# A change to a kernel

A Trainium2 kernel in raw Bass. Each change is traced through the code before it is run; then its result is given, and at the end why.

## The inputs

From the reference program:

~~~python
D_MODEL = 1024
BATCH = 1
SEQ = 512
DEPTH = 1
HG_HEADS = 8
HG_DK = 128
HG_DV = D_MODEL // HG_HEADS
HG_KW = HG_HEADS * HG_DK
HG_VW = HG_HEADS * HG_DV
CHUNK = 64
CV_WIDTH = D_MODEL
CV_GROUPS = 8
CONV_K = 3
PROJ_WIDTHS = (HG_KW, HG_KW, HG_VW, HG_VW, CV_WIDTH, CV_WIDTH, CV_WIDTH, D_MODEL, D_MODEL)
PROJ_W = sum(PROJ_WIDTHS)
SPLIT_IDX = tuple(int(v) for v in np.cumsum(PROJ_WIDTHS)[:-1])
N_KEYS = 128
N_EXPERTS = N_KEYS * N_KEYS
PK_HEADS = 8
PK_DKEY = 256
PK_HALF = PK_DKEY // 2
PK_TOPK = 16
PEER_BLOCK = 128
PLE_DIM = 256
LN_EPS = 1e-5
RMS_EPS = 1e-6
ALPHA = (2.0 * DEPTH) ** 0.25
BETA = (8.0 * DEPTH) ** -0.25
kernel_name = "hybrid_hgrn2_shortconv_peer_deepnorm"
_drawn_inputs = setup_inputs
def setup_inputs(seed: int = 0) -> dict:
    key = jax.random.key(seed)
    ks = jax.random.split(key, 20)
    f32 = jnp.float32
    nrm = lambda k, shape, s: jax.random.normal(k, shape, f32) * s
    return {
        "x": nrm(ks[0], (BATCH, SEQ, D_MODEL), 1.0),
        "p": nrm(ks[1], (DEPTH, BATCH, SEQ, PLE_DIM), 1.0),
        "w_in": nrm(ks[2], (DEPTH, D_MODEL, PROJ_W), D_MODEL ** -0.5),
        "lb_param": nrm(ks[3], (DEPTH + 1, HG_KW), 0.5),
        "hg_norm_g": 1.0 + nrm(ks[4], (DEPTH, HG_VW), 0.02),
        "conv_w": nrm(ks[5], (DEPTH, CONV_K, CV_WIDTH), CONV_K ** -0.5),
        "conv_b": nrm(ks[6], (DEPTH, CV_WIDTH), 0.02),
        "w_branch_a": nrm(ks[7], (DEPTH, HG_VW, D_MODEL), BETA * HG_VW ** -0.5),
        "w_branch_b": nrm(ks[8], (DEPTH, CV_WIDTH, D_MODEL), BETA * CV_WIDTH ** -0.5),
        "w_out": nrm(ks[9], (DEPTH, D_MODEL, D_MODEL), BETA * D_MODEL ** -0.5),
        "ln1_g": 1.0 + nrm(ks[10], (DEPTH, D_MODEL), 0.02),
        "ln1_b": nrm(ks[11], (DEPTH, D_MODEL), 0.02),
        "pk_w_q": nrm(ks[12], (DEPTH, D_MODEL, PK_HEADS * PK_DKEY), D_MODEL ** -0.5),
        "pk_sub_keys": nrm(ks[13], (DEPTH, PK_HEADS, 2, N_KEYS, PK_HALF), PK_HALF ** -0.5),
        "pk_u": nrm(ks[14], (DEPTH, N_EXPERTS, D_MODEL), D_MODEL ** -0.5),
        "pk_v": nrm(ks[15], (DEPTH, N_EXPERTS, D_MODEL), BETA),
        "ln2_g": 1.0 + nrm(ks[16], (DEPTH, D_MODEL), 0.02),
        "ln2_b": nrm(ks[17], (DEPTH, D_MODEL), 0.02),
        "ple_w_gate": nrm(ks[18], (DEPTH, D_MODEL, D_MODEL), D_MODEL ** -0.5),
        "ple_w_proj": nrm(ks[19], (DEPTH, PLE_DIM, D_MODEL), PLE_DIM ** -0.5),
    }
def setup_inputs(seed=0):
    import zlib
    import numpy as np
    out = dict(_drawn_inputs(seed))
    spreads = {}
    factors = {'hg_norm_g': 5.348, 'conv_b': 4.018, 'ln2_g': 3.176, 'ln2_b': 3.194}
    for name, (base, spread) in spreads.items():
        noise = np.random.default_rng([zlib.crc32(name.encode()), seed]).standard_normal(out[name].shape)
        drawn = base * np.exp(spread * noise) if base else spread * noise
        out[name] = __import__('jax').numpy.asarray(drawn.astype(out[name].dtype))
    for name, factor in factors.items():
        out[name] = (out[name] * factor).astype(out[name].dtype)
    return out
~~~

## The kernel

This version passes the check below. Parts that the changes do not touch are left out, as marked.

~~~python
from contextlib import ExitStack
import concourse.bass as bass
import numpy as np
from concourse import mybir
P = 128
F32 = mybir.dt.float32
F32R = mybir.dt.float32r
U32 = mybir.dt.uint32
ALU = mybir.AluOpType
# ... lines 10 to 16 stand in the diff
    KT = D // P
    HEADS = 8
    CH = 64
    PKH = sub_keys_t.shape[1] // 2
    NK = sub_keys_t.shape[2]
    TOPK = 16
    ALPHA = 2.0 ** 0.25
    LN_EPS, RMS_EPS = 1e-5, 1e-6
    PLE = p_t.shape[2] * P
    UV, DR = 6, 4
    ITEMS = TB * PKH
    BLOCK_ROWS = TOPK * PKH
    ROWS = TOPK * ITEMS
    PIECES = [(0, 1), (1, TB)]
    xf = x.rearrange("a (b p) d -> p (a b) d", p=P)
    ctx = ExitStack()
    with ctx:
        K = 1024
        at = nc.sbuf_base + (-nc.sbuf_base) % 64
        def place(name, shape, dt, offset):
            return nc.alloc_sbuf_tensor_at(name, [P] + shape, dt, offset=offset)
# ... lines 38 to 44 left out
        o_misc = o_conv + 2 * (SEQ - P + 8) * 4
# ... lines 46 to 49 left out
        oT = place("oT", [KT, SEQ], F32, o_mix)
        ycT = place("ycT", [KT, SEQ], F32, o_mix + 16 * K)
        gaT = place("gaT", [KT, SEQ], F32, o_mix + 32 * K)
        gbT = place("gbT", [KT, SEQ], F32, o_mix + 48 * K)
        xTh = place("xTh", [KT, SEQ], F32R, o_xt)
        xTl = place("xTl", [KT, SEQ], F32R, o_xt + 16 * K)
        xT = place("xT", [KT, SEQ], F32, o_xt + 16 * K)
        raw = place("raw", [4, KT, CW], F32, o_raw)
        raw_w = place("raw_w", [2, KT, CW], F32, o_w)
        def slot(i):
            return raw[:, i] if i < 4 else raw_w[:, i - 4]
# ... lines 61 to 63 left out
        def scratch(name, shape, offset, dt=F32):
            return place(name, shape, dt, offset)
        e_pos = scratch("e_pos", [2, SEQ], o_mix + 32 * K)
        qe = scratch("qe", [2, SEQ], o_mix + 36 * K)
        ke = scratch("ke", [2, SEQ], o_mix + 40 * K)
        og_silu = scratch("og_silu", [2, SEQ], o_mix + 48 * K)
        vT_sb = scratch("vT_sb", [SEQ], o_mix + 52 * K)
# ... lines 71 to 73 left out
        o_sq = scratch("o_sq", [SEQ], o_mix + 62 * K)
        z0 = o_ring
        sg_pos = scratch("sg_pos", [SEQ], z0)
        sg_neg = scratch("sg_neg", [SEQ], z0 + 2 * K)
        log_f = scratch("log_f", [SEQ], z0 + 4 * K)
        bcum = scratch("bcum", [SEQ], z0 + 6 * K)
        held = scratch("held", [P], z0 + 8 * K)
        e_neg = scratch("e_neg", [SEQ], z0 + 10 * K)
        sg_og = scratch("sg_og", [SEQ], z0 + 12 * K)
        chunk_mask = scratch("chunk_mask", [SEQ], z0 + 14 * K)
        rms_ln = scratch("rms_ln", [SEQ], z0 + 16 * K)
        rms_r = scratch("rms_r", [SEQ], z0 + 18 * K)
# ... lines 86 to 97 left out
        ch_tok = scratch("ch_tok", [HW], z0 + 41 * K)
        u_tok = scratch("u_tok", [HW], z0 + 43 * K)
        cb_tok = scratch("cb_tok", [HW], z0 + 45 * K)
        u_pad = scratch("u_pad", [2, SEQ - P + 2], o_conv)
        x_raw = scratch("x_raw", [KT, SEQ], o_mix + 16 * K)
        misc = [o_misc]
        def small(name, shape, dt=F32):
            t = place(name, shape, dt, misc[0])
            misc[0] += -(-int(np.prod(shape)) * 4 // 32) * 32
            return t
        ident = small("ident", [P])
        NV = 2 * HEADS + HEADS + 3 * KT + KT
        vecs = small("vecs", [NV])
        lb_m = small("lb_m", [HEADS])
        lb_e = small("lb_e", [2, HEADS])
        lb = small("lb", [HEADS])
        one_lb = small("one_lb", [HEADS])
        mid = small("mid", [2, TB])
        e_mid = small("e_mid", [2, TB])
        lb0, lb1 = vecs[:, 0:HEADS], vecs[:, HEADS:2 * HEADS]
# ... lines 118 to 123 stand in the diff
        ln2 = [ln2_gain[:], ln2_bias[:]]
        pT = place("pT", [PLE // P, P], F32, o_mix + 19 * K)
        x2 = place("x2", [D], F32, o_mix + 20 * K)
        x2T = place("x2T", [KT, P], F32, o_mix + 24 * K)
        gate = place("gate", [D], F32, o_mix + 28 * K)
        w_gate = place("w_gate", [KT, D], F32, o_mix + 32 * K)
        acc = oT[:, :, 0:P]
        x1T0 = ycT[:, :, 0:P]
        w_ple = place("w_ple", [PLE // P, D], F32, o_raw + 16 * K)
        carry = small("carry", [KT, 2])
        cand = small("cand", [TOPK * TOPK])
        hot = small("hot", [TOPK * TOPK])
        best = small("best", [2, TOPK])
        best_i = small("best_i", [2, TOPK], U32)
        top = small("top", [TOPK])
        pos = small("pos", [TOPK], U32)
        pos_hi, pos_lo = small("pos_hi", [TOPK], U32), small("pos_lo", [TOPK], U32)
        sel = small("sel", [2, TOPK])
        idx = small("idx", [2, TOPK], U32)
        top_e = small("top_e", [TOPK])
        e_sum, e_rec = small("e_sum", [1]), small("e_rec", [1])
        weight = small("weight", [2, TOPK])
        dots = small("dots", [2 * TOPK])
        gelu = small("gelu", [4])
        coef = small("coef", [8])
        iota16 = small("iota16", [TOPK])
        diag = small("diag", [DR, P])
        stats = small("stats", [2, 6])
        mean_var = small("mean_var", [2])
        rstd = small("rstd", [2])
        eps_rms = small("eps_rms", [1])
        eps_ln = small("eps_ln", [2])
        psum = ctx.enter_context(nc.psum_tensor("psum", [P, 8, 512], F32))
        B = [psum[:, i, :] for i in range(8)]
        x_cur = psum[:, 2:4, :].rearrange("p a d -> p (a d)")
        def sem(name):
            return ctx.enter_context(nc.semaphore(name))
# ... lines 161 to 166 stand in the diff
        raw_in = [sem(f"raw_in{i}") for i in range(6)]
        consts = sem("consts")
        lb_step = sem("lb_step")
        xt_in = [sem(f"xt_in{k}") for k in range(KT // 2)]
        xh_done, xl_done = sem("xh_done"), sem("xl_done")
        hi_done, lo_done, unit_done = sem("hi_done"), sem("lo_done"), sem("unit_done")
        f_sig, lnf_done, cum_done = sem("f_sig"), sem("lnf_done"), sem("cum_done")
        mid_done, dif_done = sem("mid_done"), sem("dif_done")
        ep_done, en_done, em_done = sem("ep_done"), sem("en_done"), sem("em_done")
        qe_done, ke_done = sem("qe_done"), sem("ke_done")
        vT_done, sgo_done, ogs_done = sem("vT_done"), sem("sgo_done"), sem("ogs_done")
        vtr_done, ktr_done, a_done = sem("vtr_done"), sem("ktr_done"), sem("a_done")
        vtok_done, ktok_done, att_done = sem("vtok_done"), sem("ktok_done"), sem("att_done")
        ds_done, st_done, o_done = sem("ds_done"), sem("st_done"), sem("o_done")
        sq_done, rms_done, rln_done, rr_done = sem("sq_done"), sem("rms_done"), sem("rln_done"), sem("rr_done")
        on_done, oT_done = sem("on_done"), sem("oT_done")
        pad_done = sem("pad_done")
        cv_step = [sem(f"cv_step{i}") for i in range(2)]
        stored = sem("stored")
        t_done = sem("t_done")
# ... lines 187 to 190 left out
        ln_step, ln_var, ln_root, ln_rec = sem("ln_step"), sem("ln_var"), sem("ln_root"), sem("ln_rec")
        x1_done = sem("x1_done")
        x1_cur = sem("x1_cur")
        row_in = [sem(f"row_in{i}") for i in range(UV)]
        dot_done, gelu_done, coef_done = sem("dot_done"), sem("gelu_done"), sem("coef_done")
        diag_done, v_used, v_half = sem("diag_done"), sem("v_used"), sem("v_half")
        tk, exp_done, idx_done = sem("tk"), sem("exp_done"), sem("idx_done")
        rec_done, weight_done = sem("rec_done"), sem("weight_done")
        acc_step = sem("acc_step")
        acc_out = sem("acc_out")
        gate_in, ple_in, ln2_in, p_in = sem("gate_in"), sem("ple_in"), sem("ln2_in"), sem("p_in")
        x2_step, x2_var, x2_root, x2_rec = sem("x2_step"), sem("x2_var"), sem("x2_root"), sem("x2_rec")
        x2_done = sem("x2_done")
        x2_tr, x2T_done = sem("x2_tr"), sem("x2T_done")
        g_mm, g_sig, p_mm, fin_step, x3_done = sem("g_mm"), sem("g_sig"), sem("p_mm"), sem("fin_step"), sem("x3_done")
        block = ctx.enter_context(nc.Block())
        TK, TK_DIFF = 25, 17
        STEPS = 15
        def search_rows(i):
# ... lines 210 to 216 stand in the diff
        UNIT_MM = KT
# ... lines 218 to 231 stand in the diff
        SEARCH = [(i, search_rows(i)) for i in range(1, ITEMS)]
        def shared(r):
            b, k = divmod(r, BLOCK_ROWS)
# ... lines 235 to 241 stand in the diff
        SHARED = [r for r in range(ROWS) if shared(r)]
        SHARED_LAG = 1
        JOBS_FIRST = OUT_ROW[-1]
        ACC_ROW = [BLOCK_ROWS * b + t for b, t in enumerate((BLOCK_ROWS - 2, 118, 44, 44))]
        def shared_to(b):
            return len([q for q in SHARED if q < BLOCK_ROWS * (b + 1)])
        def v_count(r):
            return r + 1 - len([q for q in SHARED if q <= r])
        def v_reader(r):
            if r in SHARED:
                return acc_step, SHARED.index(r) + 1
            return v_used, v_count(r)
        def row_loads(r):
            return 16 * (r // UV + 1)
        FIN_TURN = 5
        FIN_GATE = [8 + n for n in range(2 * KT)]
        FIN_P = [FIN_GATE[-1] + 2 + n for n in range(4)]
        P_BANK = (6, 4)
        LAST_PARTS = [(0, 512), (512, 768), (768, 1024)]
        LAST_BANK = (6, 7, 2)
        CONSTS = 12
        STATES = 2 * TB - 3
        wait_regs = {}
        def wait_apart(eng, semaphore, value):
            if not isinstance(value, int):
                if eng not in wait_regs:
                    wait_regs[eng] = eng.alloc_register("wait_value")
                eng.reg_mov(wait_regs[eng], value)
                value = wait_regs[eng]
                eng.wait_ge(consts, CONSTS)
            eng.wait_ge(semaphore, value)
        Q, FZ, IV, OG, CB, CC, CHH, GA, GB = range(9)
        A_UNITS = 4 * HEADS
        def unit_a(h, j):
            return 4 * h + j
        Z_PARTS = [(CHH, 0), (CC, 0), (CB, 0), (CHH, 1), (CC, 1), (CB, 1), (GA, 0), (GA, 1), (GB, 0), (GB, 1)]
        Z_BANK = [0, 1, 2, 0, 1, 2, 0, 1, 2, 0]
        LOADS = [(("a", hp, j), j) for hp in range(HEADS // 2) for j in range(4)]
        LOADS += [(("z", m, i), 2 * (m % 2) + i) for m in range(len(Z_PARTS)) for i in range(2)]
        LOADS += [(("branch0", n, i), 2 * (n % 2) + i) for n in range(4) for i in range(2)]
        LOADS += [(("out0", 0, i), 4 + i) for i in range(2)]
# ... lines 283 to 289 stand in the diff
        SLOT = dict(LOADS)
        def loaded(*name):
            names = [n for n, slot in LOADS if slot == SLOT[name]]
            return raw_in[SLOT[name]], 16 * (names.index(name) + 1)
        def blocks(pc):
            return range(*PIECES[pc])
        USES, BANK = [], []
        def use(bk, *name):
            USES.append(name)
            BANK.append(bk)
        for m in range(len(Z_PARTS)):
            if m == 5:
                use(3, "ut", 0)
                use(6, "cbt", 0)
            if m == 7:
                use(7, "ut", 1)
            if m == 8:
                use(4, "cbt", 1)
            use(Z_BANK[m], "z", m)
        use(5, "branch0", 0)
# ... lines 310 to 317 left out
        for n in range(EARLY):
            use(UNIT_BANK[n % 4], "unit", n)
        for kh in range(2):
            use(6 + kh, "turn", 0, 0, kh)
        for h in range(4):
            for i in range(4):
                use(6 + i % 2, "query", 0, h, i)
        for r in range(UNIT_END[-1] + 1):
            for h in range(4, PKH):
                for i in range(4):
                    if r == QUERY0_ROW[h] + 2 * (i // 2):
                        use(6 + i % 2, "query", 0, h, i)
            for n in range(len(UNITS)):
                if r == UNIT_END[n]:
                    use(UNIT_BANK[n % 4], "unit", n)
# ... lines 333 to 337 left out
        for h in range(PKH):
            for i in range(4):
                use(4 + i % 2, "query", 1, h, i)
        USE = {name: n for n, name in enumerate(USES)}
        def by_vector_engine(u):
            if u[0] == "z":
                return Z_PARTS[u[1]][0] == CC
            if u[0] == "unit":
                return UNITS[u[1]][0] in (CC, CB)
            return u[0] in ("ut", "cbt", "branch0", "out0", "merge", "out")
        def bank(r):
            return BANK[r]
# ... lines 350 to 356 left out
        def last_in(bk):
            return max(r for r in range(len(USES)) if bank(r) == bk)
        def chunk_end(m):
            if m < 8:
                return USE["merge", 1, m // 2, 2 * (m % 2) + 1] + 1
            return USE["out", 1, m - 8, TB - 1] + 1
        @block.sync
        def _(sp):
            def load(j, hp):
                src = w_a[j, bass.ds(hp, 1)].rearrange("a p h k n -> p (a h) k n")
                sp.dma_start(raw_a[:, j], src).then_inc(raw_in[j], 16)
            sp.dma_start(vecs[:], vec_cols).then_inc(vecs_in, 16)
            sp.dma_start(raw_a[:, 0, 0], w_a[0, 0, :, 0]).then_inc(first_in[0], 16)
            for k in range(KT // 2):
                sp.dma_start(x_raw[:, 2 * k:2 * k + 2, :], x_t[:, 2 * k:2 * k + 2, :]).then_inc(xt_in[k], 16)
            for j in range(1, 4):
                sp.dma_start(raw_a[:, j, 0], w_a[j, 0, :, 0]).then_inc(first_in[j], 16)
            for j in range(4):
                sp.dma_start(raw_a[:, j, 1], w_a[j, 0, :, 1]).then_inc(raw_in[j], 16)
            sp.dma_start(x0_sb[:], xf[:, 0, :]).then_inc(x_in[0], 16)
            with sp.Fori(1, HEADS // 2) as hp:
                for j in range(4):
                    wait_apart(sp, lo_done, 8 * hp - 8 + 5 + j)
                    load(j, hp)
            def fetch(src, *name):
                sp.dma_start(slot(SLOT[name]), src).then_inc(raw_in[SLOT[name]], 16)
            for m, (sect, q) in enumerate(Z_PARTS):
                for i in range(2):
                    if m < 2:
                        sp.wait_ge(lo_done, unit_a(HEADS - 1, 2 * m + i) + 1)
                    else:
                        sp.wait_ge(zl_done, ZQ * (m - 1))
                    fetch(w_in[sect - CB, 2 * q + i], "z", m, i)
            def fetch_pair(src, *name):
                for i in range(2):
                    fetch(src[i], *name, i)
# ... lines 393 to 398 stand in the diff
            fetch_pair(w_out[0:2], "out0", 0)
# ... lines 400 to 405 stand in the diff
            sp.wait_ge(t_done, USE["branch0", 2] + 1)
            unit_fetch(0)
            unit_fetch(1)
            sp.wait_ge(oT_done, HEADS)
            for i, g in enumerate((ln1_g, ln1_b)):
                sp.dma_start(ln1[i], g[0].partition_broadcast(P).rearrange("p (k t) -> p k t", t=P)).then_inc(ln1_in, 16)
            sp.wait_ge(t_done, USE["branch0", 3] + 1)
            fetch_pair(w_out[2:4], "out0", 1)
            sp.wait_ge(t_done, USE["out0", 0] + 1)
            fetch(pk_w_q[0], "query", 0, 0)
            fetch(pk_w_q[1], "query", 0, 1)
# ... lines 417 to 429 stand in the diff
            def first_parts(n):
                if n < TB:
# ... lines 432 to 449 stand in the diff
                else:
                    sp.wait_ge(t_done, chunk_end(m - 3))
                fetch(src, *name)
            for m in range(8):
                tail_fetch(m, (w_branch_a, w_branch_b)[m % 2][m // 2], "merge", m)
            for c in range(4):
                tail_fetch(8 + c, w_out[c], "out", c)
            def query_fetch(h):
                if h < 2:
                    sp.wait_ge(t_done, chunk_end(9 + h))
                else:
                    sp.wait_ge(t_done, USE["query", 1, h - 2, 1] + 1)
                fetch(pk_w_q[h], "query", 1, h)
            ov = out.rearrange("a (b p) d -> p (a b) d", p=P)
            def store(b):
                sp.wait_ge(x3_done, b + 1)
                sp.dma_start(ov[:, b, :], x2[:]).then_inc(stored, 16)
            def load_p(b):
                sp.dma_start(pT[:], p_t[b]).then_inc(p_in, 16)
            query_fetch(0)
# ... lines 470 to 520 left out
        def _(act):
            def hi(n, s, kind_slot, half, loads):
# ... lines 523 to 528 left out
                nc.scalar.activation(w_hi[:, s], raw_a[:, kind_slot, half],
                                     ACT.Copy).then_inc(hi_done, 1)
            def rms_tail(h):
                act.wait_ge(rms_done, h + 1)
                if not (isinstance(h, int) and h < 1):
                    act.wait_ge(oT_done, h)
# ... lines 535 to 587 left out
            def zh(n):
                m, kq = divmod(n, ZQ)
                if kq == 0:
                    for i in range(2):
                        act.wait_ge(*loaded("z", m, i))
# ... lines 593 to 599 left out
            def z_out(m):
                sect, q = Z_PARTS[m]
                r = USE["z", m]
                act.wait_ge(t_done, r + 1)
                if sect in (GA, GB):
                    act.wait_ge(oT_done, HEADS)
                    dst, f = (ga_tok if sect == GA else gb_tok)[:, q * HW:(q + 1) * HW], ACT.Sigmoid
                elif sect == CHH:
# ... lines 608 to 614 left out
                nc.scalar.activation(dst, B[bank(r)][:], f).then_inc(t_act, 1)
# ... lines 616 to 657 left out
            def mix_out(kh):
                r = USE["mixt", kh]
                act.wait_ge(t_done, r + 1)
                nc.scalar.activation(mixT[:, 4 * kh:4 * kh + 4, :].rearrange("p k t -> p (k t)"), B[bank(r)][:],
                                     ACT.Copy).then_inc(t_act, 1)
            def unit_out(n):
                sect, c = UNITS[n]
                r = USE["unit", n]
                act.wait_ge(t_done, r + 1)
                src = B[bank(r)][:, 0:SEQ - P]
                if sect == CHH:
# ... lines 669 to 672 left out
                else:
                    t = gaT if sect == GA else gbT
                    nc.scalar.activation(t[:, c, P:], src, ACT.Tanh, scale=0.5).then_inc(t_act, 1)
            def turn_out(pc, b):
                for kh in range(2):
# ... lines 678 to 680 left out
                    nc.scalar.activation(dst, B[bank(r)][:].rearrange("p (k t) -> p k t", t=P), ACT.Copy).then_inc(t_act, 1)
            def query_out(pc, h, parts=range(4)):
                bs = blocks(pc)
                n = P * len(bs)
                for i in parts:
                    r = USE["query", pc, h, i]
                    act.wait_ge(t_done, r + 1)
                    src = B[bank(r)][:, 0:n]
                    o = qhT[pc][:, i, 0:n] if i < 2 else scores[:, i - 2, h, bs[0] * P:bs[0] * P + n]
# ... lines 690 to 723 left out
            def tail_row(r):
                for h in range(4, PKH):
# ... lines 726 to 729 left out
                for n in range(len(UNITS)):
                    if n >= EARLY and r == UNIT_END[n] + 1 and not by_vector_engine(("unit", n)):
                        unit_out(n)
                for b in range(1, TB):
                    if r == NORM_ROW[b] + 1:
                        root_of(b, ln_var, ln_root, True)
                    if r == TURN_ROW[b] + 1:
                        turn_out(1, b)
                for h in range(PKH):
                    for a in range(2):
                        if r == QUERY_ROW[h][KT * a + KT - 1] + 1:
                            query_out(1, h, [a])
                    if r == SCORE_ROW[h] + 1:
# ... lines 743 to 754 left out
            for n in range(EARLY):
# ... lines 756 to 786 left out
        def _(dve):
# ... lines 788 to 802 left out
            def lo(n, s, slot, half):
                dve.wait_ge(hi_done, n + 1)
                V.tensor_tensor(w_lo[:, s], raw_a[:, slot, half],
# ... lines 806 to 809 left out
            def final(h, s):
# ... lines 811 to 816 left out
                V.tensor_tensor(oh, oh, og_silu[:, s], ALU.mult).then_inc(oT_done, 1)
# ... lines 818 to 886 left out
            def u_of(q):
# ... lines 888 to 892 left out
                V.tensor_tensor(u_tok[:], B[bank(r)][:], ch_tok[:], ALU.mult).then_inc(t_dve, 1)
            def conv0(q):
# ... lines 895 to 897 left out
                for i in range(4):
                    c, u = 4 * q + i, B[bank(r)][:, i * P:(i + 1) * P]
                    V.tensor_scalar(ycT[:, c, 0:P], u, conv_w(2, c), conv_w(3, c), ALU.mult, ALU.add).then_inc(yc0_step, 1)
                for i in range(4):
                    c, u = 4 * q + i, B[bank(r)][:, i * P:(i + 1) * P]
                    V.tensor_copy(carry[:, c, :], u[:, P - 2:P]).then_inc(yc0_step, 1)
                for i in range(4):
                    c, u = 4 * q + i, B[bank(r)][:, i * P:(i + 1) * P]
# ... lines 906 to 908 left out
                for i in range(4):
                    c, u = 4 * q + i, B[bank(r)][:, i * P:(i + 1) * P]
# ... lines 911 to 913 left out
            def gate_conv0(q):
# ... lines 915 to 918 left out
                V.tensor_tensor(y, y, B[bank(r)][:].rearrange("p (k t) -> p k t", t=P), ALU.mult).then_inc(t_dve, 1)
            def mix0(n):
# ... lines 921 to 925 left out
                if ab == 0:
                    V.tensor_tensor(mix_tok[:, d], ga_tok[:, d], B[bank(r)][:], ALU.mult).then_inc(t_dve, 1)
                else:
                    V.tensor_tensor(gb_tok[:, d], gb_tok[:, d], B[bank(r)][:], ALU.mult).then_inc(t_dve, 1)
                    dve.wait_ge(*t_reader(r))
                    V.tensor_tensor(mix_tok[:, d], mix_tok[:, d], gb_tok[:, d], ALU.add).then_inc(mix_step, 1)
            def residual0(q):
# ... lines 933 to 936 left out
                V.scalar_tensor_tensor(out=x0_sb[:, d], in0=x0_sb[:, d], scalar=ALPHA, in1=B[bank(r)][:],
# ... lines 938 to 960 left out
            def conv_in(n):
                c = UNITS[n][1]
                r = USE["unit", n]
                u, step = u_pad[:, c % 2], cv_step[c % 2]
                dve.wait_ge(t_done, r + 1)
                dve.wait_ge(*t_reader(USE["unit", n - 2]))
                V.tensor_tensor(u[:, 2:], u[:, 2:], B[bank(r)][:, 0:SEQ - P], ALU.mult).then_inc(t_dve, 1)
                dve.wait_ge(*t_reader(r))
                V.tensor_scalar(ycT[:, c, P:], u[:, 2:], conv_w(2, c), conv_w(3, c), ALU.mult, ALU.add).then_inc(step, 1)
            def conv_tap(n, j):
                c = UNITS[n][1]
# ... lines 972 to 974 left out
                V.scalar_tensor_tensor(out=ycT[:, c, P:], in0=u[:, j:j + SEQ - P], scalar=conv_w(j, c), in1=ycT[:, c, P:],
                                       op0=ALU.mult, op1=ALU.add).then_inc(step, 1)
            def conv_out(n):
                c = UNITS[n][1]
                r = USE["unit", n]
                dve.wait_ge(t_done, r + 1)
                dve.wait_ge(cv_step[c % 2], 3 * (c // 2) + 3)
                V.tensor_tensor(ycT[:, c, P:], ycT[:, c, P:], B[bank(r)][:, 0:SEQ - P], ALU.mult).then_inc(t_dve, 1)
            def merge(pc, c, i):
# ... lines 984 to 987 left out
                g = (gaT, gbT)[i // 2][:, 2 * c + i % 2, t]
                dve.wait_ge(t_done, r + 1)
                if i == 0 and c == 0:
                    dve.wait_ge(*t_reader(USE["unit", len(UNITS) - 1]))
                V.scalar_tensor_tensor(out=g, in0=g, scalar=1.0, in1=B[bank(r)][:, 0:n],
                                       op0=ALU.add, op1=ALU.mult).then_inc(t_dve, 1)
                if i >= 2:
                    k = 2 * c + i - 2
                    dve.wait_ge(*t_reader(r))
                    V.tensor_tensor(gaT[:, k, t], gaT[:, k, t], gbT[:, k, t], ALU.add).then_inc(merged, 1)
            def residual(pc, c, b):
# ... lines 999 to 1003 left out
                V.scalar_tensor_tensor(out=xs, in0=xs, scalar=2.0 * ALPHA, in1=B[bank(r)][:, 0:CW],
# ... lines 1005 to 1043 left out
            def search(i, k):
                base = TK * i
                s = i % 2
                b, h = divmod(i, PKH)
                sc = scores[:, :, h, b * P:(b + 1) * P]
                if k == 0:
                    dve.wait_ge(*t_reader(USE["query", min(i // PKH, 1), i % PKH, 3]))
# ... lines 1051 to 1170 left out
            def tail_row(r):
                for n, (sect, c) in enumerate(UNITS):
                    if sect == CC:
# ... lines 1174 to 1176 left out
                    if sect == CC and r == UNIT_END[n] + 1:
                        conv_in(n)
                    if sect == CB and r == UNIT_END[n] + 1:
                        conv_out(n)
                for n in range(16):
                    if r == MERGE_ROW[KT * n + KT - 1] + 2:
                        merge(1, n // 4, n % 4)
                for n in range(4 * (TB - 1)):
                    if r == OUT_ROW[KT * n + KT - 1] + 2:
# ... lines 1186 to 1200 left out
            for k in range(STEPS):
                search(0, k)
            for r in range(ROWS):
# ... lines 1204 to 1215 left out
                for i, rows in SEARCH:
                    for k2 in range(STEPS):
# ... lines 1218 to 1241 left out
        def _(pe):
            T = nc.tensor
            pe.wait_ge(consts, CONSTS)
            for _ in range(8):
                T.matmul(B[7][:, 0:P], ident[:], ident[:], start=True, stop=True)
            def unit(n, s, bk):
                pe.wait_ge(lo_done, n + 1)
                for k in range(KT):
                    if isinstance(n, int) and n < 2:
                        pe.wait_ge(xl_done, max(k, n) + 1)
                    for i, (w, xx) in enumerate(((w_hi, xTh), (w_lo, xTh), (w_hi, xTl))):
                        last = T.matmul(B[bk][:], w[:, s, k, :], xx[:, k, :], start=(k == 0 and i == 0),
                                        stop=(k == KT - 1 and i == 2))
                last.then_inc(unit_done, 1)
            def turn(g, s):
# ... lines 1257 to 1259 left out
                for b in range(TB):
                    last = T.transpose(B[6][:, b * P:(b + 1) * P], vT_sb[:, b * P:(b + 1) * P], ident[:])
                last.then_inc(vtr_done, 1)
                pe.wait_ge(ke_done, g + 1)
                for b in range(TB - 1):
                    last = T.transpose(B[7][:, b * P:(b + 1) * P], ke[:, s, b * P:(b + 1) * P], ident[:])
# ... lines 1266 to 1269 left out
                for b in range(TB):
                    t = slice(b * P, (b + 1) * P)
                    last = T.matmul(B[4][:, t], ke[:, s, t], qe[:, s, t], start=True, stop=True)
                last.then_inc(a_done, 1)
            def intra(g):
# ... lines 1275 to 1278 left out
                for b in range(TB):
                    T.matmul(B[5][:, b * P:(b + 1) * P], v_tok[:, b, :], att[:, b, :], start=(b == 0),
                             stop=False, skip_group_check=True)
                pe.wait_ge(ktok_done, g + 1)
                for b in range(TB - 1):
                    last = T.matmul(B[6][:, b * P:(b + 1) * P], k_tok[:, b, :], v_tok[:, b, :], start=True, stop=True,
                                    skip_group_check=True)
                last.then_inc(ds_done, 1)
            def inter(g, s):
                pe.wait_ge(st_done, STATES * g + STATES)
                for b in range(1, TB):
                    t = slice(b * P, (b + 1) * P)
                    last = T.matmul(B[5][:, t], state[:, b - 1], qe[:, s, t], start=False, stop=(b == TB - 1),
                                    skip_group_check=True)
                last.then_inc(o_done, 1)
            def mean_square(g):
                pe.wait_ge(sq_done, g + 1)
                T.matmul(B[4][:], ones[:], o_sq[:], start=True, stop=True).then_inc(rms_done, 1)
            def head(h, s):
# ... lines 1298 to 1301 left out
                unit(unit_a(h, 0), 0, 0)
# ... lines 1303 to 1305 left out
                unit(unit_a(h, 1), 1, 1)
# ... lines 1307 to 1309 left out
                unit(unit_a(h, 2), 0, 2)
# ... lines 1311 to 1313 left out
                unit(unit_a(h, 3), 1, 3)
# ... lines 1315 to 1323 left out
            def t_free(r):
                before = [q for q in range(r) if bank(q) == bank(r)]
                pe.wait_ge(*(t_reader(before[-1]) if before else AFTER_HEADS[bank(r)]))
            def z_tile(m):
                r = USE["z", m]
                t_free(r)
                for kq in range(ZQ):
                    n = ZQ * m + kq
                    pe.wait_ge(zl_done, n + 1)
                    for k2 in range(KT // ZQ):
                        k = KT // ZQ * kq + k2
                        for i, (xx, w) in enumerate(((xTh, zw_hi), (xTh, zw_lo), (xTl, zw_hi))):
                            last = T.matmul(B[bank(r)][:], xx[:, k, 0:P], w[n % 4][:, k2, :], start=(k == 0 and i == 0),
                                            stop=(k == KT - 1 and i == 2))
                    last.then_inc(t_done if kq == ZQ - 1 else zk_done, 1)
            def turn_tok(src, ready, *name):
# ... lines 1340 to 1342 left out
                for i in range(4):
                    last = T.transpose(B[bank(r)][:, i * P:(i + 1) * P], src[:, i * P:(i + 1) * P], ident[:])
                last.then_inc(t_done, 1)
            def pair0(r, name, lhs):
                t_free(r)
                for i in range(2):
                    pe.wait_ge(*loaded(*name, i))
                    for k in range(KT):
                        last = T.matmul(B[bank(r)][:, i * CW:(i + 1) * CW], lhs[:, k, 0:P], slot(SLOT[name + (i,)])[:, k, :],
                                        start=(k == 0 and i == 0), stop=(k == KT - 1), skip_group_check=True)
                last.then_inc(t_done, 1)
            def branch0(n):
                if n == 0:
                    pe.wait_ge(oT_done, HEADS)
                if n == 2:
                    pe.wait_ge(*t_reader(USE["cbt", 1]))
                pair0(USE["branch0", n], ("branch0", n), (oT, ycT)[n // 2])
            def mix_turn(kh):
                if kh == 0:
                    pe.wait_ge(mix_step, 1)
                turn_tok(mix_tok[:, kh * HW:(kh + 1) * HW], (mix_step, kh + 1), "mixt", kh)
            def out0(q):
                if q == 0:
                    pe.wait_ge(*t_reader(USE["mixt", 1]))
                pair0(USE["out0", q], ("out0", q), mixT)
            def unit_mm(n, k):
                r = USE["unit", n]
# ... lines 1370 to 1379 stand in the diff
            def merge(pc, c, i, ks=range(KT)):
                bs = blocks(pc)
                t = slice(bs[0] * P, (bs[-1] + 1) * P)
                n = P * len(bs)
                ab, half = i // 2, i % 2
                w = slot(SLOT["merge", 2 * c + ab])
                r = USE["merge", pc, c, i]
                for k in ks:
                    if k == 0:
                        pe.wait_ge(*loaded("merge", 2 * c + ab))
                        if c == 0 and i == 2:
                            pe.wait_ge(*t_reader(USE["unit", UNITS.index((CB, KT - 1))]))
                        t_free(r)
                    last = T.matmul(B[bank(r)][:, 0:n], w[:, k, half * P:half * P + P],
                                    (oT, ycT)[ab][:, k, t], start=(k == 0), stop=(k == KT - 1), skip_group_check=True)
                    if k == KT - 1:
                        last.then_inc(t_done, 1)
            def out_chunk(pc, c, b, ks=range(KT)):
                w = slot(SLOT["out", c])
                r = USE["out", pc, c, b]
                for k in ks:
                    if k == 0:
                        pe.wait_ge(*loaded("out", c))
                        pe.wait_ge(merged, KT)
                        t_free(r)
                    last = T.matmul(B[bank(r)][:, 0:CW], gaT[:, k, b * P:(b + 1) * P], w[:, k, :],
# ... lines 1406 to 1408 left out
            def turn_x(pc, b):
                pe.wait_ge(x1_done, b + 1)
                for kh in range(2):
                    r = USE["turn", pc, b, kh]
                    t_free(r)
                    for k in range(4):
                        last = T.transpose(B[bank(r)][:, k * P:(k + 1) * P],
                                           x_of(b)[:, (4 * kh + k) * P:(4 * kh + k + 1) * P], ident[:])
                    last.then_inc(t_done, 1)
            def query(pc, h, a, ks=range(KT)):
# ... lines 1419 to 1421 left out
                w = slot(SLOT["query", pc, h])
                turned = x1T0 if pc == 0 else oT[:, :, P:]
                r = USE["query", pc, h, a]
                for k in ks:
                    if k == 0:
                        pe.wait_ge(*loaded("query", pc, h))
# ... lines 1428 to 1430 left out
                    last = T.matmul(B[bank(r)][:, 0:n], w[:, k, a * P:a * P + P], turned[:, k, :],
# ... lines 1432 to 1434 left out
            def score(pc, h):
# ... lines 1436 to 1438 left out
                for a in range(2):
                    r = USE["query", pc, h, 2 + a]
                    t_free(r)
                    pe.wait_ge(*t_reader(USE["query", pc, h, a]))
                    for i in range(len(bs)):
                        last = T.matmul(B[bank(r)][:, i * P:(i + 1) * P], qhT[pc][:, a, i * P:(i + 1) * P],
# ... lines 1445 to 1447 left out
            def sum_v(r):
# ... lines 1449 to 1457 left out
                for i in range(2):
                    last = T.matmul(B[i][:], diag[:, n % DR, :], uv[:, r % UV, D + i * 512:D + (i + 1) * 512],
# ... lines 1460 to 1463 left out
            def add_acc(b):
                pe.wait_ge(acc_step, shared_to(b))
                for i in range(2):
                    T.matmul(B[i][:].rearrange("p (k t) -> p k t", t=P), ident[:], acc[:, 4 * i:4 * i + 4, :],
                             start=False, stop=False, skip_group_check=True)
            def x2_turn(b):
                for kh in range(2):
# ... lines 1471 to 1475 left out
                    for k in range(4):
                        last = T.transpose(B[6 + kh][:, k * P:(k + 1) * P],
                                           x2[:, (4 * kh + k) * P:(4 * kh + k + 1) * P], ident[:])
                    last.then_inc(x2_tr, 1)
            def gate_mm(b, n):
# ... lines 1481 to 1485 left out
                last = T.matmul(B[6 + i][:], x2T[:, k, :], w_gate[:, k, i * 512:(i + 1) * 512],
# ... lines 1487 to 1489 left out
            def proj_mm(b, n):
# ... lines 1491 to 1499 left out
                last = T.matmul(B[P_BANK[b == TB - 1] + i][:], pT[:, k, :], w_ple[:, k, i * 512:(i + 1) * 512],
# ... lines 1501 to 1503 left out
            def tail_row(r):
                for h in range(4, PKH):
                    if r == QUERY0_ROW[h]:
                        query(0, h, 0)
                        query(0, h, 1)
                    if r == QUERY0_ROW[h] + 2:
                        score(0, h)
                for n in range(len(UNITS)):
                    for i in range(UNIT_MM):
                        if r == UNIT_ROW[n][i]:
                            unit_mm(n, i)
                for n, t in enumerate(MERGE_ROW):
                    if r == t:
                        merge(1, n // (4 * KT), n // KT % 4, [n % KT])
                for n, t in enumerate(OUT_ROW):
# ... lines 1519 to 1521 left out
                for b in range(1, TB):
                    if r == TURN_ROW[b]:
                        turn_x(1, b)
                for h in range(PKH):
                    for n, t in enumerate(QUERY_ROW[h]):
                        if r == t:
                            query(1, h, n // KT, [n % KT])
                    if r == SCORE_ROW[h]:
# ... lines 1530 to 1557 left out
            for i in range(UNIT_MM):
                unit_mm(1, i)
            turn_x(0, 0)
            for h in range(4):
                query(0, h, 0)
                query(0, h, 1)
# ... lines 1564 to 1587 left out
            for i, (d0, d1) in enumerate(LAST_PARTS):
                for k in range(KT):
                    if i == 0 and k % 4 == 0:
                        pe.wait_ge(x2T_done, 2 * (TB - 1) + k // 4 + 1)
                    last = T.matmul(B[LAST_BANK[i]][:, 0:d1 - d0], x2T[:, k, :], w_gate[:, k, d0:d1],
                                    start=(k == 0), stop=(k == KT - 1), skip_group_check=True)
                last.then_inc(g_mm, 1)
def _chunks(w):
    n = w.shape[1] // CW
    return w.reshape(-1, P, n, CW).transpose(2, 1, 0, 3)
def _columns(w):
    return w.reshape(-1, P).T
def _rows(w):
    return w.reshape(-1, P, w.shape[1]).transpose(1, 0, 2)
def kernel(**inputs):
    import numpy as _np
    import concourse.bacc as _bacc
    from concourse import mybir as _mybir
    from concourse.bass_utils import run_bass_kernel_spmd as _run
    given = {name: _np.asarray(a) for name, a in inputs.items()}
# ... lines 1608 to 1619 stand in the diff
        "w_branch_b": _chunks(given["w_branch_b"][0]),
        "w_out": _chunks(given["w_out"][0]),
        "ln1_g": given["ln1_g"],
        "ln1_b": given["ln1_b"],
        "pk_w_q": _chunks(given["pk_w_q"][0]),
        "sub_keys_t": given["pk_sub_keys"][0].reshape(-1, *given["pk_sub_keys"].shape[3:]).transpose(2, 0, 1),
        "pk_uv": _np.concatenate([given["pk_u"][0], given["pk_v"][0]], axis=1),
        "ln2_g": given["ln2_g"],
        "ln2_b": given["ln2_b"],
        "ple_w_gate": _rows(given["ple_w_gate"][0]),
        "ple_w_proj": _rows(given["ple_w_proj"][0]),
    }
    nc = _bacc.Bacc("TRN2", target_bir_lowering=False, num_devices=1)
    arrays, args = {}, []
    for name, a in laid.items():
        a = _np.ascontiguousarray(a)
        arrays[f"in_{name}"] = a
        args.append(nc.dram_tensor(f"in_{name}", a.shape, _mybir.dt.from_np(a.dtype), kind="ExternalInput").ap())
    out = nc.dram_tensor("out_x", inputs["x"].shape, F32, kind="ExternalOutput").ap()
    build(nc, *args, out)
    r = _run(nc, [arrays], core_ids=[0])
    return r.results[0]["out_x"]
~~~

## The check

Each version is built for the chip and then run in the instruction-level simulator with its race detector on. The run must end, and the outputs must be finite and agree with the reference within bounds. A version can fail by a data race, a semaphore race, a deadlock, NaN or inf, wrong values, a read of memory that it has not written, or a refusal by the build. The simulator fills memory that was never written with NaN and refuses most reads of bytes that still belong to an earlier tile.

## Change 1, to the kernel above

~~~diff
--- before.py
+++ after.py
@@ -10,7 +10,7 @@
 ACT = mybir.ActivationFunctionType
 AX_X = mybir.AxisListType.X
 CW = 2 * P
-def build(nc, x, x_t, p_t, w_a, w_in, vec_cols, w_branch_a, w_branch_b, w_out,
+def build(nc, x, x_t, p_t, w_a, w_in, w_tri, vec_cols, w_branch_a, w_branch_b, w_out,
           ln1_g, ln1_b, pk_w_q, sub_keys_t, pk_uv, ln2_g, ln2_b, ple_w_gate, ple_w_proj, out):
     SEQ, D = x.shape[1], x.shape[2]
     TB = SEQ // P
@@ -118,6 +118,9 @@
         scores = place("scores", [2, PKH, SEQ], F32, o_xt)
         keysT = place("keysT", [PKH * 2, NK], F32, o_raw + 3 * 8 * K)
         uv = place("uv", [UV, 2 * D], F32, o_ring)
+        TRI0 = 4
+        tri = [gaT[:, :, P:], gbT[:, :, P:], scores[:, 0, :, P:], scores[:, 1, :, P:]]
+        TRI1 = TRI0 + 3 * len(tri)
         qhT = [small("qhT0", [2, P]), place("qhT1", [2, SEQ - P], F32, o_mix + 16 * K)]
         ln1 = [gaT[:, :, 0:P], gbT[:, :, 0:P]]
         ln2_gain, ln2_bias = place("ln2_gain", [D], F32, o_w + 12 * K), place("ln2_bias", [D], F32, o_x0)
@@ -161,6 +164,7 @@
         x_in = [sem(f"x_in{b}") for b in range(TB)]
         zh_done, zl_done, zk_done = sem("zh_done"), sem("zl_done"), sem("zk_done")
         xT_in = sem("xT_in")
+        tri_in = [sem(f"tri_in{j}") for j in range(len(tri))]
         yc0_step, yc0_done, mix_step = sem("yc0_step"), sem("yc0_done"), sem("mix_step")
         vecs_in = sem("vecs_in")
         first_in = [sem(f"first_in{j}") for j in range(4)]
@@ -210,7 +214,7 @@
             if i == 1:
                 return [k // 3 for k in range(STEPS)]
             if i == PKH:
-                return [SCORE_ROW[0] + 2 + k // 2 for k in range(STEPS)]
+                return [SCORE_ROW[0] + 2 + k // 3 for k in range(STEPS)]
             return [TOPK * (i - 2) + TOPK // 2 + k for k in range(STEPS)]
         UNITS = [(sect, 2 * cp + i) for cp in range(KT // 2) for sect in (6, 5, 4) for i in range(2)]
         UNITS += [(sect, 2 * cp + i) for sect in (7, 8) for cp in range(KT // 2) for i in range(2)]
@@ -218,14 +222,14 @@
         QUERY0_ROW = {h: 4 * (h - 4) for h in range(4, PKH)}
         EARLY = 2
         UNIT_ROW = [[-1] * UNIT_MM] * EARLY
-        UNIT_ROW += [[(UNIT_MM * n + i) * 58 // (UNIT_MM * (len(UNITS) - EARLY)) for i in range(UNIT_MM)]
+        UNIT_ROW += [[(UNIT_MM * n + i) * 61 // (UNIT_MM * (len(UNITS) - EARLY)) for i in range(UNIT_MM)]
                      for n in range(len(UNITS) - EARLY)]
         UNIT_END = [rows[-1] for rows in UNIT_ROW]
-        MERGE_ROW = [58 + n * 23 // 128 for n in range(16 * KT)]
-        OUT_ROW = [83 + n * 11 // 96 for n in range(4 * (TB - 1) * KT)]
+        MERGE_ROW = [61 + n * 23 // 128 for n in range(16 * KT)]
+        OUT_ROW = [86 + n * 11 // 96 for n in range(4 * (TB - 1) * KT)]
         NORM_ROW = [None] + [OUT_ROW[-1] + 1 + 2 * b for b in range(1, TB)]
         TURN_ROW = [None] + [NORM_ROW[b] + 3 for b in range(1, TB)]
-        Q0 = TURN_ROW[-1] + 2
+        Q0 = TURN_ROW[-1] + 1
         QUERY_ROW = [[Q0 + (n * 5 // 16 if h == 0 else 6 + n * 6 // 16 if h == 1 else 17 + 14 * (h - 2) + n * 9 // 16)
                       for n in range(2 * KT)] for h in range(PKH)]
         SCORE_ROW = [QUERY_ROW[h][-1] + 2 for h in range(PKH)]
@@ -235,7 +239,7 @@
             if b == 0:
                 if r <= OUT_ROW[-1]:
                     return True
-                return r % 3 == 1 and 106 <= r <= 120
+                return r % 3 == 1 and 109 <= r <= 120
             if b == 1:
                 return k % 2 == 0 if 4 <= k <= 30 else 30 < k <= 104 and k % 3 == 1
             return k % 4 == 0 and 4 <= k <= 30
@@ -283,7 +287,7 @@
         LOADS += [(("unit", n), n) for n in range(2)]
         LOADS += [(("out0", 1, i), 2 + i) for i in range(2)]
         LOADS += [(("query", 0, h), (4, 5, 2)[h % 3]) for h in range(PKH)]
-        LOADS += [(("unit", n), n - 2 if n < 4 else (n - 2) % 3) for n in range(2, len(UNITS) // 2)]
+        LOADS += [(("unit", n), (n - TRI1 // 2) % 3) for n in range(TRI1 // 2, len(UNITS) // 2)]
         LOADS += [(("merge", m), m % 3) for m in range(8)]
         LOADS += [(("out", c), (c + 2) % 3) for c in range(4)]
         LOADS += [(("query", 1, h), h % 2) for h in range(PKH)]
@@ -393,6 +397,8 @@
             for n in range(2):
                 sp.wait_ge(zl_done, ZQ * (len(Z_PARTS) - 1 + n))
                 fetch_pair(w_branch_a[2 * n:2 * n + 2], "branch0", n)
+            sp.wait_ge(oT_done, HEADS)
+            sp.dma_start(tri[0], w_tri[0]).then_inc(tri_in[0], 16)
             sp.wait_ge(t_done, USE["branch0", 0] + 1)
             fetch_pair(w_branch_b[0:2], "branch0", 2)
             sp.wait_ge(t_done, USE["z", len(Z_PARTS) - 1] + 1)
@@ -400,6 +406,8 @@
             sp.wait_ge(t_done, USE["branch0", 1] + 1)
             fetch_pair(w_branch_b[2:4], "branch0", 3)
             sp.dma_start(xT[:, :, P:], x_t[:, :, P:]).then_inc(xT_in, 16)
+            def tri_fetch(j):
+                sp.dma_start(tri[j], w_tri[j]).then_inc(tri_in[j], 16)
             def unit_fetch(n):
                 sect, c = UNITS[2 * n]
                 fetch(w_in[sect - CB, c // 2], "unit", n)
@@ -417,13 +425,18 @@
             sp.wait_ge(t_done, USE["out0", 1] + 1)
             sp.dma_start(keysT[:], sub_keys_t).then_inc(keys_in, 16)
             fetch(pk_w_q[2], "query", 0, 2)
+            tri_fetch(1)
+            sp.wait_ge(t_done, USE["query", 0, 0, 1] + 1)
+            fetch(pk_w_q[3], "query", 0, 3)
+            tri_fetch(2)
             sp.wait_ge(t_done, USE["unit", 1] + 1)
-            unit_fetch(2)
-            for h in (3, 4, 5):
+            unit_fetch(TRI1 // 2)
+            for h in (4, 5):
                 sp.wait_ge(t_done, USE["query", 0, h - 3, 1] + 1)
                 fetch(pk_w_q[h], "query", 0, h)
+            tri_fetch(3)
             sp.wait_ge(t_done, USE["unit", 3] + 1)
-            unit_fetch(3)
+            unit_fetch(TRI1 // 2 + 1)
             for h in (6, 7):
                 sp.wait_ge(t_done, USE["query", 0, h - 3, 1] + 1)
                 fetch(pk_w_q[h], "query", 0, h)
@@ -432,18 +445,16 @@
                     sp.dma_start(x_of(n), xf[:, n, :]).then_inc(x_in[n], 16)
                 else:
                     sp.dma_start(ln2_gain[:], ln2_g[0].partition_broadcast(P)).then_inc(ln2_in, 16)
-            for n in range(4, len(UNITS) // 2):
-                if n == 4:
+            for n in range(TRI1 // 2 + 2, len(UNITS) // 2):
+                if n == TRI1 // 2 + 2:
                     sp.wait_ge(t_done, USE["query", 0, 5, 1] + 1)
-                elif n < 7:
-                    sp.wait_ge(t_done, USE["unit", 2 * (n - 3) + 1] + 1)
                 else:
                     sp.wait_ge(t_done, USE["unit", 2 * (n - 3) + 1] + 1)
                 unit_fetch(n)
-                if n == 8:
+                if n == 11:
                     sp.wait_ge(t_done, USE["query", 0, PKH - 1, 1] + 1)
-                if 8 <= n < 8 + TB:
-                    first_parts(n - 7)
+                if 11 <= n < 11 + TB:
+                    first_parts(n - 10)
             def tail_fetch(m, src, *name):
                 if m < 3:
                     sp.wait_ge(t_done, USE["unit", len(UNITS) - 5 + 2 * m] + 1)
@@ -1370,10 +1381,16 @@
                 if k == 0:
                     if n == 0:
                         pe.wait_ge(xT_in, 16)
-                    pe.wait_ge(*loaded("unit", n // 2))
+                    if TRI0 <= n < TRI1:
+                        pe.wait_ge(tri_in[(n - TRI0) // 3], 16)
+                    else:
+                        pe.wait_ge(*loaded("unit", n // 2))
                     t_free(r)
-                half = n % 2
-                last = T.matmul(B[bank(r)][:, 0:SEQ - P], slot(SLOT["unit", n // 2])[:, k, half * P:half * P + P],
+                if TRI0 <= n < TRI1:
+                    w, part = tri[(n - TRI0) // 3], (n - TRI0) % 3
+                else:
+                    w, part = slot(SLOT["unit", n // 2]), n % 2
+                last = T.matmul(B[bank(r)][:, 0:SEQ - P], w[:, k, part * P:part * P + P],
                                 xT[:, k, P:], start=(k == 0), stop=(k == KT - 1), skip_group_check=True)
                 if k == KT - 1:
                     last.then_inc(t_done, 1)
@@ -1608,12 +1625,16 @@
     w_in = _chunks(given["w_in"][0])
     w_in = w_in.reshape(9, w_in.shape[0] // 9, *w_in.shape[1:])
     w_a = w_in[[1, 0, 2, 3]].reshape(4, -1, P, w_in.shape[3], 2, P).transpose(0, 1, 2, 4, 3, 5)
+    sections = [(sect, c) for pair in range(4) for sect in (6, 5, 4) for c in (2 * pair, 2 * pair + 1)][4:16]
+    columns = [w_in[sect, c // 2][:, :, c % 2 * P:c % 2 * P + P] for sect, c in sections]
+    w_tri = _np.stack([_np.concatenate(columns[3 * j:3 * j + 3], axis=2) for j in range(4)])
     laid = {
         "x": given["x"],
         "x_t": _rows(given["x"][0].T),
         "p_t": _rows(given["p"][0, 0].T).reshape(P, -1, 4, P).transpose(2, 0, 1, 3),
         "w_a": w_a,
         "w_in": w_in[4:],
+        "w_tri": w_tri,
         "vec_cols": _np.concatenate([_columns(given[name]) for name in
                                      ("lb_param", "hg_norm_g", "conv_w", "conv_b")], axis=1),
         "w_branch_a": _chunks(given["w_branch_a"][0]),
~~~

### Trace

1. The diff, hunk by hunk.
- `build` gains a DRAM argument `w_tri`.
- `tri` is four views: `gaT[:, :, P:]`, `gbT[:, :, P:]`, `scores[:, 0, :, P:]`, `scores[:, 1, :, P:]`. `TRI0` is 4 and `TRI1` is 4 + 3*4 = 16.
- Four semaphores `tri_in[j]` are added.
- `search_rows(PKH)`, `UNIT_ROW`, `MERGE_ROW`, `OUT_ROW`, `Q0` and the `shared` window move.
- The second `LOADS` list for units begins at n = 8, on slots 0..2.
- The sync queue gets `tri[0]` after `oT_done`, then `tri_fetch(1..3)` among the query fetches, and a shorter unit loop.
- `unit_mm` reads `tri` for units 4..15 and waits on `tri_in`.
- The host builds `w_tri` and puts it in `laid`.

2. Shapes and host order. `UNITS` begins with (6,5,4) per pair, two columns each, so 24 convolution units, then 8 GA and 8 GB. The host's `sections` repeats that order and takes `[4:16]`. Each column block is [128, 8, 128]; three concatenated on axis 2 give [128, 8, 384]. `gaT[:, :, P:]` is [128, 8, 512-128] = [128, 8, 384]. They match. Unit 4 is tri 0 part 0, unit 9 is tri 1 part 2, unit 15 is tri 3 part 2. `w_tri` sits after `w_in` in both `laid` and the signature. This closes.

3. Is `tri[0]` written over live scratch? `gaT` starts at `o_mix + 32 * K`, the place of `e_pos`, `qe` and `ke`. The load waits `sp.wait_ge(oT_done, HEADS)`, and `final` increments `oT_done` after the `o_done` chain of the last head, whose `inter` read `qe`. No printed head scratch covers offsets 44 K to 48 K. `ln1[0]` uses only columns 0:P, disjoint from P:. `unit_out` writes `gaT[:, c, P:]` first at unit 24, after waiting on its `t_done`, and matmuls complete in program order, so units 4..6 have read. `tri[1]` in `gbT` is the same case, with first use at unit 32.

4. `tri[2]` = `scores[:, 0, :, P:]`. `scores` is placed at `o_xt` with 2*8*512*4 = 32768 bytes, so plane 0 covers `o_xt` to `o_xt + 16 K`, which is `xTh`. The last printed readers of `xTh` are the head units and `z_tile`. The fetch follows `sp.wait_ge(t_done, USE["query", 0, 0, 1] + 1)`, later than every z tile on TensorE. Piece-0 query output goes to columns 0:P only. This closes.

5. `tri[3]` = `scores[:, 1, :, P:]`. Plane 1 starts at `o_xt + 16 * K`, with row h at 2048*h bytes; columns 128..511 are bytes 512..2047 of each row. Who else owns these bytes? `xT = place("xT", [KT, SEQ], F32, o_xt + 16 * K)`: same base, same row pitch, so `xT[:, k, P:]` is byte for byte `scores[:, 1, k, P:]`. `xT` is filled by `sp.dma_start(xT[:, :, P:], x_t[:, :, P:])`, and is live, since `unit_mm` multiplies by `xT[:, k, P:]` for every unit.

6. Does anything order the `tri[3]` load behind the last `xT` reader? Its preceding waits on the sync queue are `t_done` for unit 1 and `USE["query", 0, h - 3, 1] + 1` for h = 4, 5, that is queries 1 and 2 of piece 0. Queries 0..3 are issued before the row loop, so their `t_done` precedes nearly all units. The load is therefore issued with units 2..39 mostly still to come.

7. Follow TensorE. Units 2 and 3 run from `slot(SLOT["unit", 1])`, unit 4 waits `tri_in[0]`, unit 7 `tri_in[1]`, unit 10 `tri_in[2]`. None waits `tri_in[3]` before unit 13. So units 2..6 read `xT[:, k, P:]` while the `tri[3]` DMA writes the same bytes, with no semaphore from those matmuls to the DMA and none from the DMA to them. `xT_in` covers only the first load. This is an unordered read and write in SBUF.

8. Could the omitted lines restore the data or use another tensor? The matmul's moving operand is printed in the diff's context, `xT[:, k, P:], start=(k == 0)`, and both `place` lines are printed. Nothing stands between them. Even without a detector, units 13..15 would multiply `tri[3]` by itself, and all units up to 39 would use weights as activations: wrong values would follow.

9. Slots of the remaining unit loads. Unit 8 pair goes to slot 0 after unit 1, its last reader; 9 to slot 1 after unit 3; 10 to slot 2 after query 5, the last query on that slot; 11 to slot 0 after unit 17. Each follows its reader. `first_parts` runs n = 11..14 with argument 1..4, as before with n = 8..11.

10. Row schedule. `MERGE_ROW` ends at 61 + 127*23//128 = 83. `OUT_ROW` runs 86 to 96, so `NORM_ROW[3]` is 103, `TURN_ROW[3]` 106, `Q0` 107, `SCORE_ROW[0]` 113, and item 8 is searched in rows 115..119, before row 128. `turn_out(1, 3)` and the first query both fall on row 107; whether the ACT row order could stall there is partly in omitted lines, but no cycle shows.

11. Forecast: the certain fault is the `tri[3]` load over `xT[:, :, P:]`. Its unordered accesses with units 2..12 are met before any output comparison, so the race detector should report a data race. The wrong values that follow rank second.

Verdict before the run: it fails with a data race (chance of passing: 3 in 100).

### Result

The version read memory that it had not written, or went out of bounds.

~~~text
RuntimeError: Attempt to read data for sbuf tensor xT_57 (id: 14) accessed memory that's potentially conflicting with
  - scores_110 (line 37, 
~~~

## Trying a fix

Steps 5 to 7 found this fault. The refused read of `xT_57` is the unit matmul's moving operand; the listed `scores_110` writer, cut after "line 37,", is the `tri[3]` load. Its triple needs bytes dead until unit 13: `gaT[:, :, P:]` serves, reused once unit 6 has finished.

~~~diff
--- before.py
+++ after.py
@@ -120,5 +120,5 @@
         uv = place("uv", [UV, 2 * D], F32, o_ring)
         TRI0 = 4
-        tri = [gaT[:, :, P:], gbT[:, :, P:], scores[:, 0, :, P:], scores[:, 1, :, P:]]
+        tri = [gaT[:, :, P:], gbT[:, :, P:], scores[:, 0, :, P:], gaT[:, :, P:]]
         TRI1 = TRI0 + 3 * len(tri)
         qhT = [small("qhT0", [2, P]), place("qhT1", [2, SEQ - P], F32, o_mix + 16 * K)]
@@ -435,5 +435,4 @@
                 sp.wait_ge(t_done, USE["query", 0, h - 3, 1] + 1)
                 fetch(pk_w_q[h], "query", 0, h)
-            tri_fetch(3)
             sp.wait_ge(t_done, USE["unit", 3] + 1)
             unit_fetch(TRI1 // 2 + 1)
@@ -441,4 +440,6 @@
                 sp.wait_ge(t_done, USE["query", 0, h - 3, 1] + 1)
                 fetch(pk_w_q[h], "query", 0, h)
+            sp.wait_ge(t_done, USE["unit", TRI0 + 2] + 1)
+            tri_fetch(3)
             def first_parts(n):
                 if n < TB:
~~~

The load now follows the last reader of `tri[0]`, and units 13 to 15 finish before unit 24's output overwrites `gaT`. `xT` stays intact. The new wait could stall the sync queue, but unit 6 ends at row 7 and queries 4 to 7 are fetched before the wait, so no cycle appears. The remaining risk is a second fault in the moved rows or in left-out scratch, which seems the smaller weight. Chance of passing: 80 in 100.

The patched version deadlocked.

~~~text
DeadlockException: Deadlock detected!
simulate(): machine quiescent with 19 timeline(s) still parked — deadlock:
  core 0 I-12609: parked on SemWait { wait: SyncWait { sync_type: semaphore, id: 190, ant_name: Some("diag_done"), wait_mode: sem_ge_imm, wait_value: Some(21), wait_reg: None }, receive_overhead_ns: 12 }
  core 0 I-14586: parked on DeviceAcquire { device: Engine { engine: DVE, component: WAIT_STAGE }, role: OTHER, parts: DeviceParts { mask: 65535, mode: 0 } }
  core 0 I-14587: parked on DeviceAcquire { device: Engine { engine: DVE, component: WAIT_STAGE }, role: OTHER, parts: DeviceParts { mask: 65535, mode: 0 } }
  core 0 I-14588: parked on DeviceAcquire { device: Engine { engine: DVE, component: WAIT_STAGE }, role: OTHER, parts: DeviceParts { mask: 65535, mode: 0 } }
[cut]
~~~

### A second try, on top of the first

The first try cured the refused read of `xT_57`; another fault that it hid now shows. The first printed timeline waits for `diag_done` at 21; the others print only a full DVE wait stage, and the list is cut. With `shared` true up to row 96 and at 109, 112, 115 and 118, `v_count` reaches 21 at row 121. `Q0` is now 107, so `QUERY_ROW[1]` ends at 118 and `SCORE_ROW[1]` is 120. The ScalarE output likely follows at row 121, yet item 9's search starts at 16*7 + 8 = 120 and waits for it. ScalarE likely needs VectorE's dots of row 121 first: a cycle. Before the change `Q0` was 105 and `SCORE_ROW[1]` 118. The moved rows set it off. Packing query 1 into four rows restores 118.

~~~diff
--- before.py
+++ after.py
@@ -231,5 +231,5 @@
         TURN_ROW = [None] + [NORM_ROW[b] + 3 for b in range(1, TB)]
         Q0 = TURN_ROW[-1] + 1
-        QUERY_ROW = [[Q0 + (n * 5 // 16 if h == 0 else 6 + n * 6 // 16 if h == 1 else 17 + 14 * (h - 2) + n * 9 // 16)
+        QUERY_ROW = [[Q0 + (n * 5 // 16 if h == 0 else 6 + n * 4 // 16 if h == 1 else 17 + 14 * (h - 2) + n * 9 // 16)
                       for n in range(2 * KT)] for h in range(PKH)]
         SCORE_ROW = [QUERY_ROW[h][-1] + 2 for h in range(PKH)]
~~~

Query 1 still starts at row 113, behind query 0's score, and now ends at 116, so its score is at 118 and its output at 119, one row before item 9's search. Item 10 keeps the same distance: score at 134, search at 136. The order of bank uses on TensorE is unchanged. The risk is that the parked VectorE wait, which the cut message does not show, is a different one. Chance of passing: 82 in 100.

The patched version passed the check.

The pass bears out both causes, though the second edit was not run without the first and the patched version was not run on a chip. As far as it is printed, the first message names the tensor `scores_110` and line 37, where `place` allocates it, and no writer; that the `tri[3]` load wrote those bytes is read from the code. The patch cures the faults: all four triples stay. It gives up the early `tri[3]` load, since that load and the sync queue behind it wait for unit 6, and `QUERY_ROW[1]` packs 16 matmuls into four rows. That ScalarE stood behind row 121's dots was guessed at left-out lines.

## Why change 1 failed

Two rules decide. The first is the check's own: most reads of bytes that now belong to another tensor are refused, even where the read follows the write in order. Before the change, the printed piece-0 query output wrote only columns 0:P of `scores` plane 1 while the units ran, so `xT`'s columns `P:` stayed whole.

The second concerns engines that run their instructions in order. If one waits for work that another has queued behind a result the first has yet to produce, neither moves. For items 8 and up, the row schedule before the change prevents this by placing a score at least two rows before its search, with the ScalarE output between. `OUT_ROW` and `MERGE_ROW` moved by three rows and `Q0` by two, while item 9's search row stayed fixed.

A chip would be harmed by the overwrite too, by the code alone: units 13 to 15 would use weights as activations, as would later units (not run).

The trace in hindsight. Step 5 found the bytes. Step 11 went wrong: "Its unordered accesses with units 2..12 are met before any output comparison, so the race detector should report a data race." It compared the race only with wrong values and never with a refused read, though the check states that the simulator "refuses most reads of bytes that still belong to an earlier tile".

Step 7 already had what was needed. Unit 13 waits for `tri_in[3]`, so its read of `xT` comes after the complete write under `scores`: ordered, hence no race there, yet a read of overwritten bytes. The race with units 2 to 6 had to be reported first to win. It was real as an ordering gap, but the message does not report it. In the patched version no `tri` view covers `xT`.

Step 10 stopped one item short. It worked out `SCORE_ROW[0]` and item 8, whose search moves with the score, and wrote "but no cycle shows". Item 9's search does not move with its score, and the stop of the second run is inferred to lie there.

To carry over. When a new load reuses a view of one placed tensor, compute its bytes against every other `place` that overlaps them and find the last read under the other name; if reads under the old name still follow the write, even properly ordered, expect the simulator to refuse the read. When a row schedule moves, check every item whose consumer stays at a fixed row, not only the first.
